# A change to a kernel

A Trainium2 kernel in Tile. Each change is traced through the code before it is run; then its result is given, and at the end why.

## The inputs

From the reference program:

~~~python
D_MODEL = 1024
BATCH = 1
SEQ = 512
DEPTH = 2
GRID_W = 64
CTX_LEN = 256
HEAD_DIM = 64
NA_HEADS = 8
NA_WIDTH = NA_HEADS * HEAD_DIM
WIN_R = 8
WIN_C = 16
GQA_Q_HEADS = 8
GQA_KV_HEADS = 2
GQA_GROUP = GQA_Q_HEADS // GQA_KV_HEADS
GQA_WIDTH = GQA_Q_HEADS * HEAD_DIM
GQA_KV_WIDTH = GQA_KV_HEADS * HEAD_DIM
Q_BLOCK = 128
ROPE_THETA = 10000.0
ROT_AXIS = HEAD_DIM // 2
EPS = 1e-6
SPLIT_SIZES = (NA_WIDTH, NA_WIDTH, GQA_KV_WIDTH, GQA_KV_WIDTH,
               NA_WIDTH, GQA_WIDTH, NA_WIDTH, GQA_WIDTH, D_MODEL, D_MODEL)
KV_COLS = 2 * NA_WIDTH + 2 * GQA_KV_WIDTH
IN_COLS = sum(SPLIT_SIZES)
kernel_name = "hybrid_na_gqa_prefix_dit"
_drawn_inputs = setup_inputs
def setup_inputs(seed: int = 0) -> dict:
    key = jax.random.key(seed)
    ks = jax.random.split(key, 16)
    f32 = jnp.float32
    nrm = lambda k, shape, s: jax.random.normal(k, shape, f32) * s
    return {
        "x": nrm(ks[0], (BATCH, SEQ, D_MODEL), 1.0),
        "c": nrm(ks[1], (BATCH, D_MODEL), 1.0),
        "ctx": nrm(ks[2], (BATCH, CTX_LEN, D_MODEL), 1.0),
        "c_ctx": nrm(ks[3], (D_MODEL,), 1.0),
        "w_ada": nrm(ks[4], (DEPTH, D_MODEL, 3 * D_MODEL), D_MODEL ** -0.5),
        "b_ada": nrm(ks[5], (DEPTH, 3 * D_MODEL), 0.02),
        "norm_g": 1.0 + nrm(ks[6], (DEPTH, D_MODEL), 0.05),
        "w_in": nrm(ks[7], (DEPTH, D_MODEL, IN_COLS), D_MODEL ** -0.5),
        "q_norm_a": 1.0 + nrm(ks[8], (DEPTH, HEAD_DIM), 0.05),
        "k_norm_a": 1.0 + nrm(ks[9], (DEPTH, HEAD_DIM), 0.05),
        "q_norm_b": 1.0 + nrm(ks[10], (DEPTH, HEAD_DIM), 0.05),
        "k_norm_b": 1.0 + nrm(ks[11], (DEPTH, HEAD_DIM), 0.05),
        "rpb": nrm(ks[12], (DEPTH, NA_HEADS, 2 * WIN_R - 1, 2 * WIN_C - 1), 0.1),
        "w_o_a": nrm(ks[13], (DEPTH, NA_WIDTH, D_MODEL), NA_WIDTH ** -0.5),
        "w_o_b": nrm(ks[14], (DEPTH, GQA_WIDTH, D_MODEL), GQA_WIDTH ** -0.5),
        "w_out": nrm(ks[15], (DEPTH, D_MODEL, D_MODEL), D_MODEL ** -0.5),
    }
def setup_inputs(seed=0):
    import zlib
    import numpy as np
    out = dict(_drawn_inputs(seed))
    spreads = {}
    factors = {'b_ada': 3.645,
     'norm_g': 3.98,
     'q_norm_a': 8.0,
     'k_norm_a': 8.0,
     'q_norm_b': 8.0,
     'k_norm_b': 8.0,
     'rpb': 8.0}
    for name, (base, spread) in spreads.items():
        noise = np.random.default_rng([zlib.crc32(name.encode()), seed]).standard_normal(out[name].shape)
        drawn = base * np.exp(spread * noise) if base else spread * noise
        out[name] = __import__('jax').numpy.asarray(drawn.astype(out[name].dtype))
    for name, factor in factors.items():
        out[name] = (out[name] * factor).astype(out[name].dtype)
    return out
~~~

## The kernel

This version passes the check below. Parts that the changes do not touch are left out, as marked.

~~~python
from contextlib import ExitStack
import concourse.bass as bass
import concourse.tile as tile
from concourse import mybir
from concourse._compat import with_exitstack
F32 = mybir.dt.float32
F32R = mybir.dt.float32r
AF = mybir.ActivationFunctionType
ALU = mybir.AluOpType
AX = mybir.AxisListType.X
DM = 1024
NLAT = 512
NCTX = 256
NTOK = NLAT + NCTX
HD = 64
GRID_W = 64
ROWS = 8
KT = DM // 128
EPS = 1e-6
NEG = -1.0e30
# ... lines 21 to 27 stand in the diff
    return ap.bitcast(F32R)
def F(ap):
    return ap.bitcast(F32)
@with_exitstack
def hybrid_kernel(es: ExitStack, tc, x, ctx, cvec, w_ada, b_ada, small, gvec, w_in, w_o_a, w_o_b, w_out,
                  bias_int, bias_edge, rope, ident_d, out):
    nc = tc.nc
    V, S, G, T = nc.vector, nc.scalar, nc.gpsimd, nc.tensor
    cp = es.enter_context(tc.tile_pool(name="cp", bufs=1))
    bigp = es.enter_context(tc.tile_pool(name="bigp", bufs=9))
    wp = es.enter_context(tc.tile_pool(name="wp", bufs=8))
    sp = es.enter_context(tc.tile_pool(name="sp", bufs=3))
    drp = es.enter_context(tc.tile_pool(name="drp", bufs=1, space=bass.MemoryType.DRAM))
    uid = [0]
    def nm(s):
        uid[0] += 1
        return f"{s}_{uid[0]}"
    def big(name):
        return bigp.tile([128, 3072], F32, tag="big", name=nm(name))
# ... lines 47 to 52 left out
        for kind, (bufs, cols) in kinds.items():
            pool = tc.tile_pool(name=nm("ps" + kind), bufs=bufs, space=bass.MemoryType.PSUM)
            pm[kind] = (pm["es"].enter_context(pool), cols)
    def psw(n=512, kind="w"):
        pool, cols = pm[kind]
        return pool.tile([128, cols], F32, tag=kind, name=nm("ps" + kind))[:, :n]
# ... lines 59 to 68 left out
    ident = cp.tile([128, 128], F32, name="ident")
    nc.sync.dma_start(ident, ident_d)
# ... lines 71 to 76 left out
    gbc = cp.tile([128, 4, 64], F32, name="gbc")
    hx0 = [[big("hx") for _ in range(2)] for _ in range(2)]
    yT = [big("yT") for _ in range(2)]
# ... lines 80 to 86 left out
    G.memset(ehalf, -0.5)
    ones = cp.tile([128, 128], F32, name="ones")
    G.memset(ones, 1.0)
    cth = stp.tile([16, 128], F32, name="cth")
    S.activation(cth, crow, AF.Tanh, scale=0.5)
    csl = stp.tile([16, 128], F32, name="csl")
    V.scalar_tensor_tensor(csl, cth, 1.0, crow, ALU.add, ALU.mult)
    V.tensor_scalar(csl, csl, 0.5, None, ALU.mult)
    scol = cp.tile([128, 8, 2], F32, name="scol")
    pt = psw(16, "t")
    T.transpose(pt, csl, ident[0:16, 0:16])
# ... lines 98 to 100 left out
    V.tensor_tensor(sc4[:, :, 2:4], scol, F(sc4[:, :, 0:2]), ALU.subtract)
    gcol = cp.tile([128, 52], F32, name="gcol")
    pt = psw(52, "t")
    T.transpose(pt, stg, ident[0:52, 0:52])
# ... lines 105 to 108 left out
    def mod_finish(l, sums, k0, k1):
        for v in range(2):
            sh, sc = modc[:, l, v, k0:k1], modc[:, l, v, 8 + k0:8 + k1]
            V.tensor_tensor(sh, sums[:, 0, :, v], gcol[:, 16 * l + k0:16 * l + k1], ALU.add)
            V.tensor_tensor(sc, sums[:, 1, :, v], gcol[:, 16 * l + 8 + k0:16 * l + 8 + k1], ALU.add)
            V.tensor_scalar(sc, sc, 1.0, 32.0, ALU.add, ALU.mult)
            V.tensor_tensor(sc, sc, gcol[:, 32 + 8 * l + k0:32 + 8 * l + k1], ALU.mult)
    def ada_half(half, pool):
        row = pool.tile([4, 2, 512], F32, tag="row", name=nm("row"), bufs=1)
        for part in range(2):
            pt = psw()
            c0 = 1024 * part + 512 * half
            for k in range(KT):
                w = pool.tile([128, 512], F32, tag="rawx", name=nm("rawx"), bufs=8)
                nc.sync.dma_start(w, w_ada[0, 128 * k:128 * k + 128, c0:c0 + 512])
                hi = wp.tile([128, 512], F32R, tag="whi", name=nm("whi"))
                S.copy(hi, w)
                lo = wp.tile([128, 512], F32R, tag="wlo", name=nm("wlo"))
                (G if k % 3 == 2 else V).tensor_tensor(lo, w, F(hi), ALU.subtract)
                T.matmul(pt[0:4], sc4[:, k, :], hi, start=k == 0, stop=False)
                T.matmul(pt[0:4], sc4[:, k, :], lo, start=False, stop=k == KT - 1)
            S.copy(row[:, part, :], pt[0:4])
        pt = psw(32, "t")
        for part in range(2):
            for f in range(4):
                T.transpose(pt[:, 16 * part + 4 * f:16 * part + 4 * f + 4],
                            row[:, part, 128 * f:128 * f + 128], ident[0:4, 0:4])
# ... lines 136 to 138 left out
        V.tensor_tensor(sums, sums, pv[:, :, :, 2:4], ALU.add)
        mod_finish(0, sums, 4 * half, 4 * half + 4)
    def ada_steps(l, col0, nv, pool, done):
        st = {}
        def step(k):
            if k == 0:
                st["a"] = [pool.tile([128, 512], F32, tag=f"acc{v}", name=nm("acc"), bufs=1) for v in range(nv)]
# ... lines 146 to 155 left out
    def ada_cols(l, pool):
        sums = cp.tile([128, 2, 8, 2], F32, name=nm("sums"), tag="sums")
        res = []
        for ch in range(4):
            def done(accs, ch=ch):
                pt = psw(8, "t")
                for v in range(2):
                    for f in range(4):
                        T.matmul(pt[:, 2 * f + v:2 * f + v + 1], accs[v][:, 128 * f:128 * f + 128],
# ... lines 165 to 171 left out
    def ada_gate(l, pool, nv):
        gv = pool.tile([128, nv, DM], F32, tag="gate", name=nm("gate"), bufs=1)
        brow = pool.tile([128, DM], F32, tag="brow", name=nm("brow"), bufs=1)
        nc.sync.dma_start(brow, b_ada[l:l + 1, 2048:3072].to_broadcast([128, DM]))
        res = []
        for ch in range(2):
            def done(accs, ch=ch):
                for v in range(nv):
                    pt = psw(512, "t")
                    T.matmul(pt, ones, accs[v], start=True, stop=True)
                    g = gv[:, v, 512 * ch:512 * ch + 512]
                    V.tensor_tensor(g, pt, brow[:, 512 * ch:512 * ch + 512], ALU.add)
                    V.tensor_scalar(g, g, 0.5, None, ALU.mult)
            res += ada_steps(l, 2048 + 512 * ch, nv, pool, done)
        return gv, res
    def rstd(ss, n, eps_n, w):
        a = sp.tile([128, 8], F32, tag="rsa", name=nm("rsa"))
        G.tensor_scalar(a[:, :w], ss, eps_n, None, ALU.add)
        b = sp.tile([128, 8], F32, tag="rsb", name=nm("rsb"))
        G.tensor_tensor(b[:, :w], a[:, :w], ehalf[:, :w], ALU.pow)
        return b[:, :w]
    def make_hx(l, t, xt, hx, pool):
        full = pool.tile([128, 8, 128], F32, tag="full", name=nm("full"), bufs=2)
        ss = sp.tile([128, 1], F32, tag="ss1", name=nm("ss1"))
        S.activation(full.rearrange("p a b -> p (a b)"), xt, AF.Square, accum_out=ss)
        rs = rstd(ss, 1, DM * EPS, 1)
        y = pool.tile([128, DM], F32, tag="y", name=nm("y"), bufs=1)
        V.tensor_scalar(y, xt, rs, None, ALU.mult)
        v = 0 if t < 4 else 1
        full = pool.tile([128, 8, 128], F32, tag="full", name=nm("full"), bufs=2)
        for h in range(2):
            pt = psw(512, "t")
            for k in range(4):
                T.transpose(pt[:, 128 * k:128 * k + 128], y[:, 512 * h + 128 * k:512 * h + 128 * k + 128], ident)
            for k in range(4):
                kk = 4 * h + k
                S.activation(full[:, kk, :], pt[:, 128 * k:128 * k + 128], AF.Identity,
                             bias=modc[:, l, v, kk:kk + 1], scale=modc[:, l, v, 8 + kk:9 + kk])
            hi = hx[0][h].rearrange("p (k n) -> p k n", k=4)[:, :, 128 * t:128 * t + 128]
            lo = hx[1][h].rearrange("p (k n) -> p k n", k=4)[:, :, 128 * t:128 * t + 128]
            V.tensor_copy(R(hi), full[:, 4 * h:4 * h + 4, :])
            V.tensor_tensor(R(lo), full[:, 4 * h:4 * h + 4, :], hi, ALU.subtract)
    def start_y(t, pool, yT):
        xt = xts0[t]
        junk = pool.tile([128, DM], F32, tag="junk", name=nm("junk"), bufs=1)
        ss = sp.tile([128, 1], F32, tag="ss1", name=nm("ss1"))
        S.activation(junk, xt, AF.Square, accum_out=ss)
        rs = rstd(ss, 1, DM * EPS, 1)
        V.tensor_scalar(xt, xt, rs, None, ALU.mult)
        for h in range(2):
            pt = psw(512, "t")
            for k in range(4):
                T.transpose(pt[:, 128 * k:128 * k + 128], xt[:, 512 * h + 128 * k:512 * h + 128 * k + 128], ident)
            d = yT[h].rearrange("p (k n) -> p k n", k=4)[:, :, 128 * t:128 * t + 128]
            (S.copy if h else V.tensor_copy)(d, pt.rearrange("p (k n) -> p k n", k=4))
    def start_mod(k, yT, hx):
        d = yT[k // 4].rearrange("p (k n) -> p k n", k=4)[:, k % 4, :]
        for v, (n0, n1) in enumerate(((0, 512), (512, 768))):
            V.tensor_scalar(d[:, n0:n1], d[:, n0:n1], modc[:, 0, v, 8 + k:9 + k], modc[:, 0, v, k:k + 1],
                            ALU.mult, ALU.add)
        hi, lo = hx_k(hx, 0, k), hx_k(hx, 1, k)
        S.copy(R(hi), d)
        (G if k % 3 == 2 else V).tensor_tensor(R(lo), d, hi, ALU.subtract)
    def load_w(src, col0, n, nk, lo_eng, k0=0):
        res = []
        for k in range(k0, k0 + nk):
            raw = raw_tile()
            nc.sync.dma_start(raw[:, :n], src[128 * k:128 * k + 128, col0:col0 + n])
            hi = wp.tile([128, 512], F32R, tag="whi", name=nm("whi"))
            S.copy(hi[:, :n], raw[:, :n])
            lo = wp.tile([128, 512], F32R, tag="wlo", name=nm("wlo"))
            e = lo_eng(k)
            e.tensor_tensor(lo[:, :n], raw[:, :n], F(hi[:, :n]), ALU.subtract)
            res.append((hi, lo))
        return res
    pool_lo = lambda k: G
    mix_lo = lambda k: V if k % 2 == 1 else G
    def hx_k(hx, part, k):
        return hx[part][k // 4].rearrange("p (k n) -> p k n", k=4)[:, k % 4, :]
    def mm3(ps, lhs, rhs, first, last):
        T.matmul(ps, lhs[0], rhs[0], start=first, stop=False)
        T.matmul(ps, lhs[0], rhs[1], start=False, stop=False)
        T.matmul(ps, lhs[1], rhs[0], start=False, stop=last)
    def tok_mm(ps, w, n, a, t, k0, k1):
        for k in range(k0, k1):
            hi, lo = a(0, k), a(1, k)
            mm3(ps, (R(hi[:, 128 * t:128 * t + 128]), R(lo[:, 128 * t:128 * t + 128])),
                (w[k][0][:, :n], w[k][1][:, :n]), k == 0, k == KT - 1)
    def tok_proj(w, n, a, t, evac):
        ps = psw(n)
        tok_mm(ps, w, n, a, t, 0, KT)
        evac(t, ps)
    def chan_proj(w, f, a, n0, n1, evac):
        ps = psw(n1 - n0)
        nk = len(w)
        for k in range(nk):
            hi, lo = a(0, k), a(1, k)
            mm3(ps, (w[k][0][:, 128 * f:128 * f + 128], w[k][1][:, 128 * f:128 * f + 128]),
                (R(hi[:, n0:n1]), R(lo[:, n0:n1])), k == 0, k == nk - 1)
        evac(f, n0, n1, ps)
    hp = {}
    def run(fill, n):
        for _ in range(min(n, len(fill))):
            fill.pop(0)()
    def head_rstd(ps, nh):
        sq = hp["p"].tile([128, 512], F32, tag="sq", name=nm("sq"), bufs=2)
        S.activation(sq[:, :64 * nh], ps, AF.Square)
        ss = sp.tile([128, 8], F32, tag="ss8", name=nm("ss8"))
        V.tensor_reduce(ss[:, :nh], sq[:, :64 * nh].rearrange("p (h d) -> p h d", d=64), AX, ALU.add)
        return rstd(ss[:, :nh], nh, HD * EPS, nh)
    def mul_heads(dst, ps, rs, nh):
# ... lines 283 to 292 stand in the diff
        V.tensor_tensor(R(lo), ps, hi, ALU.subtract)
    def evac_va(dsts):
        def f(t, ps):
            d = dsts[t // 3].rearrange("p (t n) -> p t n", t=3)[:, t % 3, :]
            d = d.rearrange("p (r q d) -> p r q d", q=4, d=64)
            s = ps.rearrange("p (r e d) -> p r e d", e=2, d=64)
# ... lines 299 to 316 stand in the diff
        qt = 6 if first else 4
        a_hx = lambda part, k: hx_k(hx, part, k)
        spans = [(0, 512), (512, 768)] if first else [(0, 512)]
        W = w_in[l]
        gq = gcol[:, 48 + 2 * l:49 + 2 * l]
# ... lines 322 to 328 stand in the diff
            for t in range(5):
                pss.append(psw())
                tok_mm(pss[t], w, 512, a_hx, t, 0, 4)
# ... lines 332 to 338 stand in the diff
            tok_proj(w, 512, a_hx, 5, ev)
            bg = ada_cols(1, hp["p"])
        else:
# ... lines 342 to 348 stand in the diff
        gk8 = cp.tile([128, 64], F32, name="gk8", tag="gk8")
        G.tensor_scalar(gk8, gbc[:, 2 * l + 1, :], 8.0, None, ALU.mult)
        grow = (gbc[:, 2 * l, :], gk8)
        with tc.tile_pool(name=f"rot{l}", bufs=1) as rp:
            cosn = rp.tile([128, 2, 4, 64], F32, name=nm("cosn"))
            nc.sync.dma_start(cosn, rope)
            for i in range(2):
                for j in range(2):
                    G.tensor_tensor(tabs[:, i, j], cosn[:, j],
                                    grow[i].unsqueeze(1).to_broadcast([128, 4, 64]), ALU.mult)
        va = [big("va0"), big("va1")]
        w = load_w(W, C_AV, 512, KT, mix_lo)
# ... lines 361 to 383 stand in the diff
                        res.append(lambda f=f, n0=n0, n1=n1: chan_proj(st["w"], f, a_hx, n0, n1, evac))
                return res
            def g_pieces(col0, dst):
                st = {}
                def evac(f, n0, n1, ps):
                    d = dst.rearrange("p (f n) -> p f n", f=4)[:, f, n0:n1]
                    S.activation(d, ps, AF.Tanh, scale=0.5)
                def ld():
                    st["w"] = load_w(W, col0, 512, KT, pool_lo)
                res = [ld]
                for f in range(4):
                    for n0, n1 in spans:
                        res.append(lambda f=f, n0=n0, n1=n1: chan_proj(st["w"], f, a_hx, n0, n1, evac))
                return res
            def softmax_tail(p, n, r, pieces, eng=None):
                V.reciprocal(r, r)
                for i, (c0, c1) in enumerate(pieces):
                    if eng is None:
                        V.tensor_scalar(p[:, c0:c1], p[:, c0:c1], r[:, i:i + 1], 0.5, ALU.mult, ALU.mult)
                    else:
                        G.tensor_scalar(r[:, i:i + 1], r[:, i:i + 1], 0.5, None, ALU.mult)
                        G.tensor_tensor(p[:, c0:c1], p[:, c0:c1],
                                        r[:, i:i + 1].to_broadcast([128, c1 - c0]), ALU.mult)
            def transpose_split(blocks, n0=0, n1=512):
                pt = psw(512, "t")
                for src, c0 in blocks:
                    if c0 is None:
                        T.transpose(pt.rearrange("p (s n) -> p s n", n=64)[:, 0:8:7, :], src, ident)
                    else:
                        T.transpose(pt[:, c0:c0 + 128], src, ident)
                hi = att["p"].tile([128, 512], F32R, tag="pth", name=nm("pth"))
                lo = att["p"].tile([128, 512], F32R, tag="ptl", name=nm("ptl"))
                S.copy(hi[:, n0:n1], pt[:, n0:n1])
                V.tensor_tensor(lo[:, n0:n1], pt[:, n0:n1], F(hi[:, n0:n1]), ALU.subtract)
                return hi, lo
            def head_out(po, e, dst):
                n = dst.shape[-1]
                m, o = 64 * e, 64 * (1 - e)
                t1 = att["p"].tile([128, 512], F32, tag="ho", name=nm("ho"), bufs=1)
# ... lines 423 to 465 stand in the diff
                    T.matmul(ps[:, c0:c0 + n], q, sl(kl), start=False, stop=True)
            def cut(a, b):
                return lambda k: k[:, a:b]
            def ctx_scores(q, kh, kl):
                pss = ps_score()
# ... lines 471 to 480 stand in the diff
                softmax_tail(p, 512, r, [(0, 256), (256, 512)])
                return p
            def ctx_values(p, vsl, dst, e):
                hi, lo = transpose_split(
                    [(p[:, 256 * i + 128 * k:256 * i + 128 * k + 128], 256 * k + 128 * i)
                     for k in range(2) for i in range(2)])
                po = psw(256, "v")
                for k in range(2):
                    T.matmul(po, vsl(4 + k), hi[:, 256 * k:256 * k + 256], start=k == 0, stop=False)
                    T.matmul(po, vsl(4 + k), lo[:, 256 * k:256 * k + 256], start=False, stop=k == 1)
                head_out(po, e, dst)
            def p_tile():
                return att["p"].tile([128, att["w"]], F32, tag="p", name=nm("p"), bufs=att["np"])
            def ps_score(n=512):
                return psw(n, "s")
            def open_att(name, width, n_p):
                st = ExitStack()
                att["p"] = st.enter_context(tc.tile_pool(name=name, bufs=2))
                att["w"], att["np"] = width, n_p
                return st
            open_ps(w=(2, 512), t=(2, 512), s=(3, 512), v=(1, 512))
            na_es = open_att(f"na{l}", 512, NP_NA)
            za = big("za")
            fill = z_pieces(C_AZ, za)
            bint = att["p"].tile([128, 512], F32, tag="bint", name=nm("bint"), bufs=1)
            bedg = att["p"].tile([128, 512], F32, tag="bedg", name=nm("bedg"), bufs=1)
            V.memset(bint[:, 256:512], 0.0)
            V.memset(bedg[:, 256:512], 0.0)
            V.memset(bedg[0:64, 128:256], NEG)
            V.memset(bedg[64:128, 0:128], NEG)
            def load_bias(h):
                nc.sync.dma_start(bint[:, 0:256], bias_int[l, h])
# ... lines 513 to 536 stand in the diff
                for i in range(4):
                    pss = ps_score()
                    qi = q[:, 128 * i:128 * i + 128]
                    if i == 0:
                        scores(pss, qi, kh, kl, [(0, 128, cut(0, 128)), (128, 384, cut(384, 768))])
                    else:
                        o = 128 * (i - 1)
                        step = 512 - o
                        def sl(k, o=o, step=step):
                            a = k[:, o:o + 256]
                            return bass.AP(tensor=a.tensor, offset=a.offset,
                                           ap=[a.ap[0], [step, 2], [1, 256]])
# ... lines 549 to 558 stand in the diff
                    ps_.append(p)
                return ps_
            def na_values(h, ps_):
                pe, p0, p1, p2 = ps_
                e = h % 2
                def vsl(t):
                    d = va[t // 3].rearrange("p (t n) -> p t n", t=3)[:, t % 3, :]
                    return R(d[:, 128 * h:128 * h + 128])
                po = psw(512, "v")
                for k in range(2):
                    c0 = 256 + 128 * k
                    hi, lo = transpose_split(
                        [(pe[:, c0:c0 + 128], None)]
                        + [(pp[:, c0:c0 + 128], 64 + 128 * i) for i, pp in enumerate((p0, p1, p2))])
                    T.matmul(po, vsl(4 + k), hi, start=k == 0, stop=False)
                    T.matmul(po, vsl(4 + k), lo, start=False, stop=False)
                hi, lo = transpose_split([(pe[:, 0:128], None), (p0[:, 0:128], 64), (p0[:, 128:256], 192),
                                          (p1[:, 0:128], 320)], 0, 448)
                for a in (hi, lo):
                    T.matmul(po[:, 0:192], vsl(0), a[:, 0:192], start=False, stop=False)
                    T.matmul(po[:, 64:320], vsl(1), a[:, 192:448], start=False, stop=False)
                hi, lo = transpose_split([(pe[:, 128:256], None), (p1[:, 128:256], 64), (p2[:, 0:128], 192),
                                          (p2[:, 128:256], 320)], 64, 512)
                for a in (hi, lo):
                    T.matmul(po[:, 192:448], vsl(2), a[:, 64:320], start=False, stop=False)
                    T.matmul(po[:, 320:512], vsl(3), a[:, 320:512], start=False, stop=a is lo)
# ... lines 585 to 610 stand in the diff
                    if first:
                        e = h % 2
                        zv = dst.rearrange("p (f n) -> p f n", f=4)
# ... lines 614 to 632 stand in the diff
                S.copy(R(d[:, :, 2, :]), s)
                V.tensor_tensor(R(d[:, :, 1, :]), s, d[:, :, 0, :], ALU.subtract)
# ... lines 635 to 649 stand in the diff
            bp_es.close()
            gq_es = open_att(f"gq{l}", 768, NP_GQ)
# ... lines 652 to 670 stand in the diff
                    pss = ps_score(768)
# ... lines 672 to 680 stand in the diff
                return ps_
            def gq_values(h, ps_):
                e, kv = h % 2, h // 4
                def vsl(t):
                    return R(vb[:, t, kv, 64 * e:64 * e + 128])
                po = psw(512, "v")
                for k in range(6):
                    hi, lo = transpose_split([(pp[:, 128 * k:128 * k + 128], 128 * i)
                                              for i, pp in enumerate(ps_)])
                    T.matmul(po, vsl(k), hi, start=k == 0, stop=False)
                    T.matmul(po, vsl(k), lo, start=False, stop=k == 5)
                zv = zb.rearrange("p (f n) -> p f n", f=4)
# ... lines 693 to 706 stand in the diff
            extra = lambda name: mp.tile([128, 3072], F32, tag="extra", name=nm(name))
            gv, bg = ada_gate(l, mp, 2 if first else 1)
            tgb[0], tga[1], tgb[1] = big("tgb0"), big("tga1"), extra("tgb1")
            fill = g_pieces(C_GB, tgb[0]) + g_pieces(C_GA + 512, tga[1]) + g_pieces(C_GB + 512, tgb[1])
            per_bg = -(-len(bg) // len(fill))
            while fill:
                run(fill, 1)
                run(bg, per_bg)
            run(bg, len(bg))
            def hilo(src, name):
                hi, lo = big(name + "h"), big(name + "l")
                sv = src.rearrange("p (f n) -> p f n", f=4)
                hv = hi.rearrange("p (f n) -> p f n", f=4)
                lv = lo.rearrange("p (f n) -> p f n", f=4)
                for f in range(4):
                    S.copy(R(hv[:, f, :ntok]), sv[:, f, :ntok])
                    G.tensor_tensor(R(lv[:, f, :ntok]), sv[:, f, :ntok], hv[:, f, :ntok], ALU.subtract)
                return hv, lv
            gate_a = hilo(za, "ga")
            gate_b = hilo(zb, "gb")
            ach = {"a": lambda part, k: gate_a[part][:, k, :], "b": lambda part, k: gate_b[part][:, k, :]}
            mg = []
            for half in range(2):
                ta = tga[half].rearrange("p (f n) -> p f n", f=4)
                tb = tgb[half].rearrange("p (f n) -> p f n", f=4)
                mh, ml = big("mh"), big("ml")
# ... lines 733 to 735 left out
                def evac_a(f, n0, n1, ps, ta=ta):
                    V.scalar_tensor_tensor(ta[:, f, n0:n1], ta[:, f, n0:n1], 1.0, ps, ALU.add, ALU.mult)
                def evac_b(f, n0, n1, ps, ta=ta, tb=tb, mhv=mhv, mlv=mlv):
                    a, b = ta[:, f, n0:n1], tb[:, f, n0:n1]
                    V.scalar_tensor_tensor(b, b, 1.0, ps, ALU.add, ALU.mult)
                    V.tensor_tensor(a, a, b, ALU.add)
                    S.copy(R(mhv[:, f, n0:n1]), a)
                    V.tensor_tensor(R(mlv[:, f, n0:n1]), a, mhv[:, f, n0:n1], ALU.subtract)
                for br, wd, ev in (("a", w_o_a, evac_a), ("b", w_o_b, evac_b)):
                    w = load_w(wd[l], 512 * half, 512, 4, mix_lo)
                    for f in range(4):
                        for n0, n1 in spans:
                            chan_proj(w, f, ach[br], n0, n1, ev)
            nt = 6 if first else 4
            xv = [a.rearrange("p (t n) -> p t n", t=3) for a in (big("xt0"), extra("xt1"))]
            xts = []
            for t in range(nt):
                xt = xv[t // 3][:, t % 3, :]
                nc.sync.dma_start(xt, x_src(t) if first else xs1[128 * t:128 * t + 128, :])
                xts.append(xt)
            a_m = lambda part, k: mg[k // 4][part][:, k % 4, :]
            for n in range(2):
                w = load_w(w_out[l], 512 * n, 512, KT, mix_lo)
                def evac_o(t, ps, n=n):
                    cs = slice(512 * n, 512 * n + 512)
                    t1 = mp.tile([128, 512], F32, tag="t1", name=nm("t1"), bufs=2)
                    V.tensor_tensor(t1, ps, gv[:, 0 if t < 4 else 1, cs], ALU.mult)
                    xt = xts[t]
                    V.tensor_tensor(xt[:, cs], xt[:, cs], t1, ALU.add)
                    if not first:
                        nc.sync.dma_start(o_lat[16 * t:16 * t + 16][:, :, cs], xt[:, cs])
# ... lines 767 to 771 left out
                for t in range(nt):
                    tok_proj(w, 512, a_m, t, evac_o)
                    run(late, len(late) - 1)
                run(late, len(late))
# ... lines 776 to 780 left out
    def second_half():
        ada_half(1, npool)
        nc.sync.dma_start(gbc, gvec.to_broadcast([128, 256]))
# ... lines 784 to 788 left out
    def nxt():
        if not hx1:
            hx1.extend([[big("hx") for _ in range(2)] for _ in range(2)])
# ... lines 792 to 794 left out
_INS = ['x', 'ctx', 'cvec', 'w_ada', 'b_ada', 'small', 'gvec', 'w_in', 'w_o_a', 'w_o_b', 'w_out',
        'bias_int', 'bias_edge', 'rope', 'ident']
_OUTS = [((1, 512, 1024), 'float32')]
def _layout(inputs):
# ... lines 799 to 814 left out
    half = 16
    inv = (1.0 / (np.float32(10000.0) ** (np.arange(half, dtype=np.float32) / np.float32(half)))).astype(np.float32)
    tok = np.arange(NLAT)
    row, col = (tok % 8).astype(np.float32), (tok // 8).astype(np.float32)
    cs, sn = [], []
    for pos in (row, col):
        ang = pos[:, None] * inv[None, :]
        cc, ss = np.cos(ang).astype(np.float32), np.sin(ang).astype(np.float32)
        cs += [cc, cc]
# ... lines 824 to 841 left out
    for i, (shape, dtype) in enumerate(_OUTS):
# ... lines 843 to 849 left out
~~~

## The check

Each version is built for the chip and then run in the instruction-level simulator with its race detector on. The run must end, and the outputs must be finite and agree with the reference within bounds. A version can fail by a data race, a semaphore race, a deadlock, NaN or inf, wrong values, a read of memory that it has not written, or a refusal by the build. The simulator fills memory that was never written with NaN and refuses most reads of bytes that still belong to an earlier tile. Tile gives a tile its slot at its first write; tiles of one tag take their slots in the order in which the code first writes them, while other ready work may be reordered; a deadlock over slots is found when the kernel is built.

## Change 1, to the kernel above

~~~diff
--- before.py
+++ after.py
@@ -21,7 +21,7 @@
 NP_NA = 8
 NP_GQ = 7
 NA_POOL = (1, 3)
-GQ_POOL = (3,)
+GQ_POOL = (1, 3)
 C_AK, C_AV, C_BKV, C_AQ, C_BQ, C_AZ, C_BZ, C_GA, C_GB = (
     0, 512, 1024, 1280, 1792, 2304, 2816, 3328, 4352)
 def R(ap):
@@ -283,10 +283,32 @@
         V.tensor_tensor(dst.rearrange("p (h d) -> p h d", d=64),
                         ps.rearrange("p (h d) -> p h d", d=64),
                         rs.unsqueeze(2).to_broadcast([128, nh, 64]), ALU.mult)
-    def evac_na(dst):
+    def to_channels(y, npair, dst, t, perm, g):
+        n = 128 * npair
+        pt = psw(n, "t")
+        for j in range(npair):
+            T.transpose(pt[:, 128 * j:128 * j + 128], y[:, 128 * j:128 * j + 128], ident)
+        if perm and t in (0, 3):
+            src = pt.rearrange("p (j s n) -> p j s n", j=npair, s=2)
+            d = dst[:, :, 0:512].rearrange("p j (s n) -> p j s n", n=64)
+            if t == 0:
+                d = d[:, :, 0:3:2, :]
+            else:
+                src, d = src[:, :, ::-1, :], d[:, :, 1:8:6, :]
+        else:
+            c0 = 128 * t + (64 if perm and t < 4 else 0)
+            src = pt.rearrange("p (j n) -> p j n", j=npair)
+            d = dst[:, :, c0:c0 + 128]
+        if g is None:
+            S.copy(d, src)
+        else:
+            S.activation(d, src, AF.Copy, scale=g)
+    def evac_na(dst, perm, g):
         def f(t, ps):
             rs = head_rstd(ps, 8)
-            mul_heads(dst[:, 512 * t:512 * t + 512], ps, rs, 8)
+            y = hp["p"].tile([128, 512], F32, tag="y", name=nm("y"), bufs=2)
+            mul_heads(y, ps, rs, 8)
+            to_channels(y, 4, dst, t, perm, g)
         return f
     def split_v(ps, hi, lo, hi_src=None):
         S.copy(R(hi), ps)
@@ -299,18 +321,20 @@
             hi, lo = d[:, :, 0:4:3, :], d[:, :, 1:3, :]
             split_v(s, hi, lo)
         return f
-    def rope_heads(dst, ps, rs, nh, ta, tb):
-        n = 64 * nh
+    def rope_heads(npair, ps, rs, ta, tb, dst, t):
+        nh, n = 2 * npair, 128 * npair
         y = hp["p"].tile([128, 512], F32, tag="ry", name=nm("ry"), bufs=3)
         mul_heads(y[:, :n], ps, rs, nh)
+        r = hp["p"].tile([128, 512], F32, tag="rr", name=nm("rr"), bufs=3)
         yv = y[:, :n].rearrange("p (h d) -> p h d", d=64)
-        dv = dst.rearrange("p (h d) -> p h d", d=64)
-        V.tensor_tensor(dv, yv, ta.unsqueeze(1).to_broadcast([128, nh, 64]), ALU.mult)
+        rv = r[:, :n].rearrange("p (h d) -> p h d", d=64)
+        V.tensor_tensor(rv, yv, ta.unsqueeze(1).to_broadcast([128, nh, 64]), ALU.mult)
         if tb is not None:
             G.tensor_tensor(yv, yv, tb.unsqueeze(1).to_broadcast([128, nh, 64]), ALU.mult)
-            dg = dst.rearrange("p (g s j) -> p g s j", s=2, j=16)
+            rg = r[:, :n].rearrange("p (g s j) -> p g s j", s=2, j=16)
             yg = y[:, :n].rearrange("p (g s j) -> p g s j", s=2, j=16)
-            G.tensor_tensor(dg, dg, yg[:, :, ::-1, :], ALU.add)
+            G.tensor_tensor(rg, rg, yg[:, :, ::-1, :], ALU.add)
+        to_channels(r, npair, dst, t, False, None)
     def layer(l, hx, nxt, mid):
         first = l == 0
         ntok = NTOK if first else NLAT
@@ -322,7 +346,7 @@
         gk = cp.tile([128, 1], F32, name=nm("gk"))
         V.tensor_scalar(gk, gcol[:, 49 + 2 * l:50 + 2 * l], 8.0, None, ALU.mult)
         bgp_es = ExitStack()
-        ka = big("ka")
+        kav = big("ka").rearrange("p (j n) -> p j n", j=4)
         if first:
             w = load_w(W, C_AK, 512, 4, mix_lo)
             pss = []
@@ -332,7 +356,7 @@
             mid()
             w += load_w(W, C_AK, 512, 4, mix_lo, 4)
             hp["p"] = bgp_es.enter_context(tc.tile_pool(name=f"cp{l}", bufs=1))
-            ev = evac_na(ka)
+            ev = evac_na(kav, False, gk)
             for t in range(5):
                 tok_mm(pss[t], w, 512, a_hx, t, 4, 8)
                 ev(t, pss[t])
@@ -342,7 +366,7 @@
             hp["p"] = bgp_es.enter_context(tc.tile_pool(name=f"cp{l}", bufs=1))
             w = load_w(W, C_AK, 512, KT, mix_lo)
             for t in range(6):
-                tok_proj(w, 512, a_hx, t, evac_na(ka))
+                tok_proj(w, 512, a_hx, t, evac_na(kav, False, gk))
             bg = []
         per_bg = -(-len(bg) // (6 + qt))
         tabs = cp.tile([128, 2, 2, 4, 64], F32, name="tabs", tag="tabs")
@@ -361,23 +385,23 @@
         for t in range(6):
             tok_proj(w, 512, a_hx, t, evac_va(va))
             run(bg, per_bg)
-        qa = big("qa")
+        qav = big("qa").rearrange("p (j n) -> p j n", j=4)
         w = load_w(W, C_AQ, 512, KT, mix_lo)
         for t in range(qt):
-            tok_proj(w, 512, a_hx, t, evac_na(qa))
+            tok_proj(w, 512, a_hx, t, evac_na(qav, True, gq))
             run(bg, per_bg)
         run(bg, len(bg))
         bgp_es.close()
         att = {}
         if True:
-            def z_pieces(col0, dst):
+            def z_pieces(col0, dst, eng=pool_lo):
                 st = {}
                 def evac(f, n0, n1, ps):
                     d = dst.rearrange("p (f n) -> p f n", f=4)[:, f, n0:n1]
                     S.activation(d, ps, AF.Tanh, scale=0.5)
                     V.scalar_tensor_tensor(d, d, 1.0, ps, ALU.add, ALU.mult)
                 def ld():
-                    st["w"] = load_w(W, col0, 512, KT, pool_lo)
+                    st["w"] = load_w(W, col0, 512, KT, eng)
                 res = [ld]
                 for f in range(4):
                     for n0, n1 in spans:
@@ -423,43 +447,30 @@
                 S.copy(t1[m:m + 64, :n], po[o:o + 64, :n])
                 V.tensor_tensor(t1[m:m + 64, :n], po[m:m + 64, :n], t1[m:m + 64, :n], ALU.add)
                 G.tensor_tensor(dst, dst, t1[m:m + 64, :n], ALU.mult)
-            def split_rows(src, hi, lo, g):
-                if len(src.shape) == 3:
-                    hi, lo = (a.rearrange("p (s n) -> p s n", n=64) for a in (hi, lo))
-                if g is None:
-                    S.copy(hi, src)
-                    V.tensor_tensor(lo, src, F(hi), ALU.subtract)
-                else:
-                    S.activation(hi, src, AF.Copy, scale=g)
-                    V.scalar_tensor_tensor(lo, src, g, F(hi), ALU.mult, ALU.subtract)
             def rows(a, half):
                 return a[64 * half:64 * half + 64]
-            def stage_k(ps, c0, c1, kh, kl, g):
-                for e in range(2):
-                    gg = None if g is None else rows(g, e)
-                    split_rows(rows(ps, e), rows(kh[e], e)[:, c0:c1], rows(kl[e], e)[:, c0:c1], gg)
-                    S.copy(rows(kh[e], 1 - e)[:, c0:c1], F(rows(kh[e], e)[:, c0:c1]))
-            def stage_q(ps, c0, c1, qs, g, half):
-                for e in range(2):
-                    gg = None if g is None else rows(g, e)
-                    split_rows(rows(ps, e), rows(qs[e], half(e))[:, c0:c1], rows(qs[e], 1 - half(e))[:, c0:c1], gg)
-            def k_tiles():
-                kh = [att["p"].tile([128, 768], F32R, tag=f"kh{e}", name=nm("kh"), bufs=1) for e in range(2)]
-                kl = [att["p"].tile([128, 768], F32R, tag=f"kl{e}", name=nm("kl"), bufs=1) for e in range(2)]
-                for e in range(2):
-                    V.tensor_scalar(rows(kl[e], 1 - e).rearrange("p (a b) -> p a b", b=128),
+            def k_tile(e, zero):
+                kh = att["p"].tile([128, 768], F32R, tag=f"kh{e}", name=nm("kh"), bufs=1)
+                kl = att["p"].tile([128, 768], F32R, tag=f"kl{e}", name=nm("kl"), bufs=1)
+                if zero:
+                    V.tensor_scalar(rows(kl, 1 - e).rearrange("p (a b) -> p a b", b=128),
                                     rows(ones, 1 - e).unsqueeze(1).to_broadcast([64, 6, 128]),
                                     0.0, None, ALU.mult)
                 return kh, kl
-            def q_tiles():
+            def stage_k(src, e, kh, kl, dup):
+                k = rows(src, e)
+                V.tensor_copy(rows(kh, e), k)
+                S.copy(rows(kh, 1 - e), k)
+                G.tensor_tensor(rows(kl, e), k, F(rows(kh, e)), ALU.subtract)
+                if dup:
+                    S.copy(rows(kl, 1 - e), F(rows(kl, e)))
+            def stage_q(src, e):
                 n = 768 if first else 512
-                return [att["p"].tile([128, n], F32R, tag=f"qs{e}", name=nm("qs"), bufs=1) for e in range(2)]
-            def load_k(src, kh, kl, g):
-                for t0, t1 in ((0, 4), (4, 6)):
-                    pt = psw(128 * (t1 - t0), "t")
-                    for t in range(t0, t1):
-                        T.transpose(pt[:, 128 * (t - t0):128 * (t - t0) + 128], src(t), ident)
-                    stage_k(pt, 128 * t0, 128 * t1, kh, kl, g)
+                qs = att["p"].tile([128, n], F32R, tag=f"qs{e}", name=nm("qs"), bufs=1)
+                q = rows(src, e)[:, :n]
+                S.copy(rows(qs, e), q)
+                V.tensor_tensor(rows(qs, 1 - e), q, F(rows(qs, e)), ALU.subtract)
+                return qs
             def scores(ps, q, kh, kl, cuts):
                 for c0, n, sl in cuts:
                     T.matmul(ps[:, c0:c0 + n], q, sl(kh), start=True, stop=False)
@@ -471,10 +482,10 @@
                 for i in range(2):
                     scores(pss, q[:, 512 + 128 * i:640 + 128 * i], kh, kl,
                            [(256 * i, 256, cut(512, 768))])
-                mx = sp.tile([128, 2], F32, tag="mx", name=nm("mx"), bufs=4)
+                mx = sp.tile([128, 2], F32, tag="mx", name=nm("mx"), bufs=8)
                 V.tensor_reduce(mx, pss.rearrange("p (i n) -> p i n", i=2), AX, ALU.max, negate=True)
                 p = p_tile()
-                r = sp.tile([128, 2], F32, tag="r", name=nm("r"), bufs=4)
+                r = sp.tile([128, 2], F32, tag="r", name=nm("r"), bufs=8)
                 for i in range(2):
                     S.activation(p[:, 256 * i:256 * i + 256], pss[:, 256 * i:256 * i + 256], AF.Exp,
                                  bias=mx[:, i:i + 1], accum_out=r[:, i:i + 1])
@@ -513,24 +524,6 @@
                 for i in range(2):
                     nc.sync.dma_start(bedg[64 * i:64 * i + 64, 128 * i:128 * i + 128],
                                         bias_edge[l, h, 64 * i:64 * i + 64])
-            def na_stage(j, kh, kl):
-                qs = q_tiles()
-                cs = slice(128 * j, 128 * j + 128)
-                kv = ka.rearrange("p (t n) -> p t n", t=6)
-                qv = qa.rearrange("p (t n) -> p t n", t=6)
-                load_k(lambda t: kv[:, t, cs], kh, kl, gk)
-                pt = psw(512, "t")
-                for t in range(4):
-                    T.transpose(pt[:, 128 * t:128 * t + 128], qv[:, t, cs], ident)
-                stage_q(pt[:, 64:448], 128, 512, qs, gq, lambda e: e)
-                ends = pt.rearrange("p (s n) -> p s n", n=64)[:, 0:8:7, :]
-                stage_q(ends, 0, 128, qs, gq, lambda e: e)
-                if first:
-                    pt = psw(256, "t")
-                    for t in range(2):
-                        T.transpose(pt[:, 128 * t:128 * t + 128], qv[:, 4 + t, cs], ident)
-                    stage_q(pt, 512, 768, qs, gq, lambda e: e)
-                return qs
             def na_scores(h, q, kh, kl):
                 load_bias(h)
                 ps_ = []
@@ -549,10 +542,10 @@
                         for kk, b in ((kh, True), (kl, False)):
                             T.matmul(pss.rearrange("p (s n) -> p s n", s=2), qi, sl(kk), start=b, stop=not b)
                     p = p_tile()
-                    mx = sp.tile([128, 2], F32, tag="mx", name=nm("mx"), bufs=4)
+                    mx = sp.tile([128, 2], F32, tag="mx", name=nm("mx"), bufs=8)
                     V.tensor_tensor_reduce(p[:, :512], pss, bedg if i == 0 else bint, -1.0, 3e38,
                                            ALU.add, ALU.min, mx[:, 0:1])
-                    r = sp.tile([128, 2], F32, tag="r", name=nm("r"), bufs=4)
+                    r = sp.tile([128, 2], F32, tag="r", name=nm("r"), bufs=8)
                     S.activation(p[:, :512], p[:, :512], AF.Exp, bias=mx[:, 0:1], scale=-1.0,
                                  accum_out=r[:, 0:1])
                     softmax_tail(p, 512, r[:, 0:1], [(0, 512)], G if i in NA_POOL else None)
@@ -585,26 +578,25 @@
                 zv = za.rearrange("p (f n) -> p f n", f=4)
                 head_out(po, e, zv[64 * e:64 * e + 64, h // 2, 0:512])
                 return vsl
-            def pipeline(fill, scores_of, values_of):
-                per = -(-len(fill) // 8)
+            def pipeline(fill, spread, scores_of, values_of):
+                n = len(fill)
                 prev = None
                 for h in range(8):
                     st = scores_of(h)
-                    run(fill, per)
                     if prev is not None:
                         values_of(h - 1, prev)
+                    run(fill, len(fill) - (n - n * min(h + 1, spread) // spread))
                     prev = st
                 values_of(7, prev)
                 run(fill, len(fill))
-            hold = {}
-            akh, akl = k_tiles()
+            akt = [k_tile(e, True) for e in range(2)]
             def na_first(h):
-                if h % 2 == 0:
-                    hold["q"] = na_stage(h // 2, akh, akl)
-                e = h % 2
-                q = hold["q"][e]
-                ps_ = na_scores(h, q, akh[e], akl[e])
-                return ps_, ctx_scores(q, akh[e], akl[e]) if first else None
+                j, e = h // 2, h % 2
+                kh, kl = akt[e]
+                stage_k(kav[:, j, :], e, kh, kl, False)
+                q = stage_q(qav[:, j, :], e)
+                ps_ = na_scores(h, q, kh, kl)
+                return ps_, ctx_scores(q, kh, kl) if first else None
             def values_of(dst, f):
                 def g(h, st):
                     vsl = f(h, st[0])
@@ -614,19 +606,19 @@
                         ctx_values(st[1], vsl, zv[64 * e:64 * e + 64, h // 2, 512:768], e)
                 return g
             run(fill, 1 + len(spans))
-            pipeline(fill, na_first, values_of(za, na_values))
+            pipeline(fill, 7, na_first, values_of(za, na_values))
             na_es.close()
             open_ps(w=(5, 512), t=(3, 512))
             bp_es = ExitStack()
             hp["p"] = bp_es.enter_context(tc.tile_pool(name=f"bp{l}", bufs=2))
             vb = big("vb")[:, 0:2304].rearrange("p (t h n) -> p t h n", t=6, h=2)
-            kb = big("kb")[:, 0:768].rearrange("p (t n) -> p t n", t=6)
+            kbv = big("kb")[:, 0:768].rearrange("p (j n) -> p j n", j=1)
             def evac_bkv(t, ps):
                 rs = head_rstd(ps[:, 0:128], 2)
                 if t < 4:
-                    rope_heads(kb[:, t, :], ps[:, 0:128], rs, 2, tabs[:, 1, 0, t], tabs[:, 1, 1, t])
+                    rope_heads(1, ps[:, 0:128], rs, tabs[:, 1, 0, t], tabs[:, 1, 1, t], kbv, t)
                 else:
-                    rope_heads(kb[:, t, :], ps[:, 0:128], rs, 2, gk8, None)
+                    rope_heads(1, ps[:, 0:128], rs, gk8, None, kbv, t)
                 s = ps[:, 128:256].rearrange("p (h d) -> p h d", d=64)
                 d = vb[:, t].rearrange("p h (q d) -> p h q d", d=64)
                 S.copy(R(d[:, :, 0, :]), s)
@@ -635,15 +627,14 @@
             w = load_w(W, C_BKV, 256, KT, mix_lo)
             for t in range(6):
                 tok_proj(w, 256, a_hx, t, evac_bkv)
-            qb = big("qb")
+            qbv = big("qb").rearrange("p (j n) -> p j n", j=4)
             w = load_w(W, C_BQ, 512, KT, mix_lo)
             def evac_bq(t, ps):
                 rs = head_rstd(ps, 8)
-                d = qb[:, 512 * t:512 * t + 512]
                 if t < 4:
-                    rope_heads(d, ps, rs, 8, tabs[:, 0, 0, t], tabs[:, 0, 1, t])
+                    rope_heads(4, ps, rs, tabs[:, 0, 0, t], tabs[:, 0, 1, t], qbv, t)
                 else:
-                    rope_heads(d, ps, rs, 8, gbc[:, 2 * l, :], None)
+                    rope_heads(4, ps, rs, gbc[:, 2 * l, :], None, qbv, t)
             for t in range(qt):
                 tok_proj(w, 512, a_hx, t, evac_bq)
             zb = big("zb")
@@ -652,19 +643,10 @@
             open_ps(w=(1, 512), t=(2, 512), s=(2, 1024), v=(1, 512))
             tga = [big("tga0"), None]
             tgb = [None, None]
-            fill = z_pieces(C_BZ, zb) + g_pieces(C_GA, tga[0])
-            gkh, gkl = k_tiles()
-            load_k(lambda t: kb[:, t, :], gkh, gkl, None)
-            qv = qb.rearrange("p (t n) -> p t n", t=6)
-            def gq_stage(j):
-                qs = q_tiles()
-                cs = slice(128 * j, 128 * j + 128)
-                for t0, t1 in ((0, 4), (4, 6)) if first else ((0, 4),):
-                    pt = psw(128 * (t1 - t0), "t")
-                    for t in range(t0, t1):
-                        T.transpose(pt[:, 128 * (t - t0):128 * (t - t0) + 128], qv[:, t, cs], ident)
-                    stage_q(pt, 128 * t0, 128 * t1, qs, None, lambda e: j // 2)
-                return qs
+            fill = z_pieces(C_BZ, zb, mix_lo) + g_pieces(C_GA, tga[0])
+            gkt = [k_tile(e, False) for e in range(2)]
+            for e in range(2):
+                stage_k(kbv[:, 0, :], e, gkt[e][0], gkt[e][1], True)
             def gq_scores(q, kh, kl):
                 ps_ = []
                 for i in range(4):
@@ -672,9 +654,9 @@
                     scores(pss, q[:, 128 * i:128 * i + 128], kh, kl,
                            [(0, 512, cut(0, 512)), (512, 256, cut(512, 768))])
                     p = p_tile()
-                    mx = sp.tile([128, 2], F32, tag="mx", name=nm("mx"), bufs=4)
+                    mx = sp.tile([128, 2], F32, tag="mx", name=nm("mx"), bufs=8)
                     V.tensor_reduce(mx[:, 0:1], pss, AX, ALU.max, negate=True)
-                    r = sp.tile([128, 2], F32, tag="r", name=nm("r"), bufs=4)
+                    r = sp.tile([128, 2], F32, tag="r", name=nm("r"), bufs=8)
                     S.activation(p, pss, AF.Exp, bias=mx[:, 0:1], accum_out=r[:, 0:1])
                     softmax_tail(p, 768, r[:, 0:1], [(0, 768)], G if i in GQ_POOL else None)
                     ps_.append(p)
@@ -693,14 +675,12 @@
                 head_out(po, e, zv[64 * e:64 * e + 64, h // 2, 0:512])
                 return vsl
             def gq_first(h):
-                if h % 2 == 0:
-                    hold["q"] = gq_stage(h // 2)
-                e, kv = h % 2, h // 4
-                q = hold["q"][e]
-                ps_ = gq_scores(q, gkh[kv], gkl[kv])
-                return ps_, ctx_scores(q, gkh[kv], gkl[kv]) if first else None
+                kh, kl = gkt[h // 4]
+                q = stage_q(qbv[:, h // 2, :], h % 2)
+                ps_ = gq_scores(q, kh, kl)
+                return ps_, ctx_scores(q, kh, kl) if first else None
             run(fill, 1 + len(spans))
-            pipeline(fill, gq_first, values_of(zb, gq_values))
+            pipeline(fill, 9, gq_first, values_of(zb, gq_values))
             gq_es.close()
         with tc.tile_pool(name=f"mrg{l}", bufs=1) as mp:
             open_ps(w=(6, 512), t=(2, 512))
~~~

### Trace

1. Hunks in order.
 - `GQ_POOL` becomes `(1, 3)`.
 - New `to_channels` takes a "t" PSUM tile, transposes, and evacuates into channel-major `dst`. `evac_na` gains tag "y" (2 bufs, 2 KiB each).
 - `rope_heads` writes a new "rr" tile (3 bufs) and calls `to_channels`.
 - `ka`, `qa`, `kb`, `qb` become the views `kav`, `qav`, `kbv`, `qbv`.
 - `z_pieces` gains `eng`. `k_tile`, `stage_k` and `stage_q` replace the old staging. `mx` and `r` go from 4 to 8 bufs.
 - `pipeline` gains `spread` and runs fill after `values_of`. `na_first` and `gq_first` stage per head.

2. Query permutation. The old code put token blocks 0 and 7 (64 wide) at columns 0:128, and `pt[:, 64:448]` at 128:512. New, t=0: source blocks 0, 1 go to `0:3:2`, that is blocks 0 and 2, columns 0 and 128. t=1: c0 = 128+64 = 192, and tokens 128..255 belong at 192..319. t=2: c0 = 320. t=3: the reversed source gives blocks 7, 6, and `1:8:6` gives blocks 1 and 7, so token block 7 lands at 64 and block 6 at 448. Together these fill 0..511 exactly once. For t=4, 5, c0 is 512 and 640, which `ctx_scores` reads as 512:768. The mapping is unchanged.

3. Is every staged column written? `kav` and `kbv` receive t=0..5, 768 columns, in both layers. `qav` and `qbv` receive qt tiles: 768 columns in layer 0 and 512 in layer 1. `stage_q` reads `[:, :n]` with n = 768 or 512 accordingly. Nothing unwritten is read.

4. Gains. Old keys were scaled by `gk` and old queries by `gq` while staging, each through `rows(g, e)`, so both halves of those columns hold the head's gain. Now `S.activation(d, src, AF.Copy, scale=g)` applies the full `[128,1]` column to a 128-channel pair, and the Trainium skill's ScalarE page allows a per-partition scale operand and PSUM reads. The rope branch still passes None because `tabs`, `gk8` or `gbc` already carry the gain.

5. NA score algebra for e=1. `kh` rows 64:128 and rows 0:64 both hold rounded k; `kl` rows 64:128 hold the residue and rows 0:64 are zero from `k_tile(e, True)`. `qs` rows 64:128 hold high q and rows 0:64 hold low q. The `kh` product is q_hi·k_hi + q_lo·k_hi, and the `kl` product is q_hi·k_lo. These are the old terms.

6. GQ places high q by h%2 but chooses K by h//4. Does h=1 (kv 0, e=1) meet a missing half? `k_tile(e, False)` skips zeroing, but `stage_k(..., True)` writes `rows(kl, e)` and then copies it into `rows(kl, 1 - e)`. Both halves of `kh` and `kl` are full, so either placement works; the extra q_lo·k_lo term only refines the product. All 768 columns come from `kbv[:, 0, :]`.

7. Operand legality. GPSIMD in `stage_k` subtracts SBUF from SBUF, never PSUM. The two inputs of `V.tensor_tensor(rows(qs, 1 - e), q, F(rows(qs, e)))` both start at partition 64e, so the quadrant hazard on the VectorE page does not apply; only the output moves. Tiles fed to the matmuls are written through F32R views. The new GPSIMD share at GQ i=1 touches p and r, both in SBUF.

8. Does `head_out` multiply a gate not yet produced, now that fill follows `values_of`? Head h needs piece f = h//2, and `run(fill, 1 + len(spans))` finishes f=0 first. NA layer 0: n=6, and before values(h-1) the pieces done are 6h//7. h=3: 18//7=2, needs 2. h=5: 30//7=4, needs 4. h=7: 42//7=6, needs 6. Each is met with nothing to spare.

9. Same count elsewhere. NA layer 1: n=3, so 9//7=1, 15//7=2, 21//7=3 against 1, 2, 3. GQ layer 0: n=18-3=15, so 5, 8, 11 against 2, 4, 6. GQ layer 1: n=8, so 2, 4, 6 against 1, 2, 3. The count passed to `run` never goes negative, and leftovers run at the end, so every read gate is produced earlier in the code.

10. Big slots, nine. NA holds four hx, ka, va0, va1, qa and za: nine. GQ holds four hx, za, vb, kb, qb, zb: nine, with tga0 as the tenth. kb's last reads are the two `stage_k` calls, ahead of any fill piece, so its slot frees for tga0 without needing qb, which now lives to h=7. No cycle appears there.

11. Attention slots. p needs five per head in layer 0 against 8 and 7 slots, so late p tiles of head h wait for values(h-1). Those values need the previous p, "t", "v" and pieces counted in step 8, none needing a later p. Staging used "t" before and no longer does. `qs{e}` has one buffer and waits only on scores(h-2). More `mx` and `r` slots remove waits.

12. Does `to_channels` starve on "t" while five `pss` are held? It takes one "t" tile, four transposes and one ScalarE read, then releases it; `ada_cols` uses "t" equally briefly. The `open_ps` lines before the first projection are left out, but `ada_half`, in that phase, already takes "t" tiles. Transposes write disjoint columns of one bank without accumulating.

13. Space. "y" adds 4 KiB to `cp{l}`, and "rr" adds 6 KiB to `bp{l}`, giving sq 4 + ry 6 + rr 6 = 16 KiB. `cp{l}` closes before NA attention opens and `bp{l}` before GQ attention opens; the NA tiles alone come to 48 KiB (K 12, q 6, p 16, split 8, ho 2, bias 4) and are unchanged. The small sp tiles add hundreds of bytes. The whole total cannot be formed.

14. Rewrites of `kh` at h+2 follow reads at h through the same tile, so Tile orders them. The riskiest access is `G.tensor_tensor(dst, dst, ...)` on za after the fill move; `n * min(h + 1, spread) // spread` with spread 7 closes it exactly. The forecast is that the version passes, with remaining doubt in slot scheduling and unseen space.

Verdict before the run: it passes the check (chance of passing: 84 in 100).

### Result

The version passed the check.

## Why change 1 passed

A near version read memory that it had not written, or went out of bounds:

~~~text
RuntimeError: Attempt to read data for sbuf tensor za_376_1612 (id: 335) accessed memory that's potentially conflicting with
  - yT_8_91 (line 46, id: 15)
~~~

From that version to this one:

~~~diff
--- before.py
+++ after.py
@@ -579,5 +579,5 @@
                 head_out(po, e, zv[64 * e:64 * e + 64, h // 2, 0:512])
                 return vsl
-            def pipeline(fill, scores_of, values_of):
+            def pipeline(fill, spread, scores_of, values_of):
                 n = len(fill)
                 prev = None
@@ -586,5 +586,5 @@
                     if prev is not None:
                         values_of(h - 1, prev)
-                    run(fill, len(fill) - n * (8 - h) // 9)
+                    run(fill, len(fill) - (n - n * min(h + 1, spread) // spread))
                     prev = st
                 values_of(7, prev)
@@ -607,5 +607,5 @@
                 return g
             run(fill, 1 + len(spans))
-            pipeline(fill, na_first, values_of(za, na_values))
+            pipeline(fill, 7, na_first, values_of(za, na_values))
             na_es.close()
             open_ps(w=(5, 512), t=(3, 512))
@@ -681,5 +681,5 @@
                 return ps_, ctx_scores(q, kh, kl) if first else None
             run(fill, 1 + len(spans))
-            pipeline(fill, gq_first, values_of(zb, gq_values))
+            pipeline(fill, 9, gq_first, values_of(zb, gq_values))
             gq_es.close()
         with tc.tile_pool(name=f"mrg{l}", bufs=1) as mp:
~~~

The riskiest point is the gate product in `head_out`, `G.tensor_tensor(dst, dst, t1[m:m + 64, :n], ALU.mult)`: it reads `za` columns that a fill piece must have written first, and fill now runs after `values_of`.

In layer 0 NA, 9 pieces less the 3 run first leave n = 6. `values_of(6)` needs all 6, because it reads f = 3 in both spans, 0:512 and 512:768. It runs in the trip h = 7, so only pieces run through trip 6 count.

The near version's `n * (8 - h) // 9` leaves 6·2//9 = 1 piece after trip 6, so 5 are done. The missing one is f = 3, columns 512:768. `ctx_values` for head 6 multiplies exactly that region. Its bytes still belong to the slot's earlier tile, hence the message naming `za_376_1612` against `yT_8_91`. The message gives no index, but by this count no other read of `za` comes ahead of its piece. In layer 1 the near formula meets every need (1, 2, 3).

The passing line gives `n * min(h + 1, spread) // spread` with spread 7: 6·7//7 = 6 after trip 6, and 2 and 4 at the earlier needs. The deciding rule, a write before the first read, comes from the check and the message; the counts come from the code.

The trace in hindsight. The forecast was right. Step 8 decided it: it compares pieces done with pieces needed before each `values_of` call and finds 2, 4, 6 against 2, 4, 6, "with nothing to spare". The near version's single missing piece confirms that margin. Step 9 recounts correctly too: 1, 2, 3; then 5, 8, 11; then 2, 4, 6.



Step 12 rested partly on left-out `open_ps` lines, and step 13 could not form the whole space total. The pass settles both in the simulator and the build, together with the slot doubts of steps 10 and 11. It settles nothing about a chip run.

To carry over. When filler work that produces a consumer's operand is moved behind that consumer in a software pipeline, count the pieces finished before each consumer call, with the real floors, and compare with the highest index that it reads, including the context columns of the last pair of heads.
